# A change to a kernel

A Trainium2 kernel in Tile for eight cores. Each change is traced through the code before it is run; then its result is given, and at the end why.

## The inputs

From the reference program:

~~~python
D_MODEL = 1024
BATCH = 1
SEQ = 256
DEPTH = 1
D_FF = 2816
A_HEADS = 8
A_HEAD_DIM = 64
A_WIDTH = A_HEADS * A_HEAD_DIM
MOBA_BLOCK = 256
MOBA_TOPK = 3
Q_CHUNK = 64
G_GROUPS = 8
G_CHUNK = 128
G_WIDTH = 512
G_GROUP_DIM = G_WIDTH // G_GROUPS
IN_WIDTH = 3 * A_WIDTH + 2 * G_WIDTH
N_BRANCHES = 2
EPS = 1e-6
kernel_name = "hybrid_moba_gmlp_macaron_block"
_drawn_inputs = setup_float32
def setup_float32(seed: int = 0) -> dict:
    key = jax.random.key(0)
    ks = jax.random.split(key, 24)
    L, D = DEPTH, D_MODEL
    def w(k, shape, fan_in, mult=1.0):
        return jax.random.normal(k, shape, jnp.float32) * (mult * fan_in ** -0.5)
    def gain(k, shape):
        return 1.0 + 0.05 * jax.random.normal(k, shape, jnp.float32)
    def bias(k, shape, s=0.02):
        return s * jax.random.normal(k, shape, jnp.float32)
    return {
        "x": jax.random.normal(ks[0], (BATCH, SEQ, D), jnp.float32),
        "ffn1_norm": gain(ks[1], (L, D)),
        "ffn1_w_gate": w(ks[2], (L, D, D_FF), D),
        "ffn1_w_up": w(ks[3], (L, D, D_FF), D),
        "ffn1_w_down": w(ks[4], (L, D_FF, D), D_FF),
        "mix_norm": gain(ks[5], (L, D)),
        "w_in": w(ks[6], (L, D, IN_WIDTH), D),
        "gmlp_ln_g": gain(ks[7], (L, G_WIDTH)),
        "gmlp_ln_b": bias(ks[8], (L, G_WIDTH)),
        "gmlp_w_s": w(ks[9], (L, G_GROUPS, G_CHUNK, G_CHUNK), G_CHUNK, 0.5),
        "gmlp_b_s": 1.0 + bias(ks[10], (L, G_GROUPS, G_CHUNK), 0.05),
        "w_branch_attn": w(ks[11], (L, A_WIDTH, D), A_WIDTH),
        "w_branch_gmlp": w(ks[12], (L, G_WIDTH, D), G_WIDTH),
        "w_gate": w(ks[13], (L, D, N_BRANCHES * D), D),
        "b_gate": bias(ks[14], (L, N_BRANCHES * D)),
        "w_out": w(ks[15], (L, D, D), D),
        "ffn2_norm": gain(ks[16], (L, D)),
        "ffn2_w_gate": w(ks[17], (L, D, D_FF), D),
        "ffn2_w_up": w(ks[18], (L, D, D_FF), D),
        "ffn2_w_down": w(ks[19], (L, D_FF, D), D_FF),
        "final_norm": gain(ks[20], (D,)),
    }
def setup_float32(seed=0):
    import zlib
    import numpy as np
    out = dict(_drawn_inputs(seed))
    spreads = {}
    factors = {'gmlp_ln_g': 8.0,
     'gmlp_ln_b': 34.678,
     'gmlp_b_s': 3.592,
     'b_gate': 8.0,
     'ffn2_norm': 3.061}
    for name, (base, spread) in spreads.items():
        noise = np.random.default_rng([zlib.crc32(name.encode()), seed]).standard_normal(out[name].shape)
        drawn = base * np.exp(spread * noise) if base else spread * noise
        out[name] = __import__('jax').numpy.asarray(drawn.astype(out[name].dtype))
    for name, factor in factors.items():
        out[name] = (out[name] * factor).astype(out[name].dtype)
    return out
def setup_inputs():
    return {k: jnp.asarray(v).astype(jnp.bfloat16) for k, v in setup_float32(0).items()}
~~~

## The kernel

This version passes the check below. Lines that stand in the diff are not repeated here, as marked.

~~~python
import ml_dtypes
import numpy as np
import concourse.bass as bass
from concourse import mybir
BF = mybir.dt.bfloat16
F32 = mybir.dt.float32
I32 = mybir.dt.int32
AF = mybir.ActivationFunctionType
OP = mybir.AluOpType
AX = mybir.AxisListType
ET = mybir.EngineType
C8 = ("core_a", "core_b", "hbm")
EPS = 1e-6
P = 128
CH = (128, 128, 96)
def input_shard_spec():
    return {
        "ffn1_w_gate": (None, None, C8),
        "ffn1_w_up": (None, None, C8),
        "ffn1_w_down": (None, C8, None),
        "gmlp_ln_g": (None, C8),
        "gmlp_ln_b": (None, C8),
        "gmlp_w_s": (None, C8, None, None),
        "gmlp_b_s": (None, C8, None),
        "w_branch_attn": (None, None, C8),
        "w_branch_gmlp": (None, None, C8),
        "w_out": (None, None, C8),
        "ffn2_norm": (None, C8),
        "ffn2_w_gate": (None, None, C8),
        "ffn2_w_up": (None, None, C8),
        "ffn2_w_down": (None, None, C8),
        "final_norm": (C8,),
    }
def _consts():
    c = np.zeros((P, 400), np.float32)
    c[:, 0:128] = np.eye(P)
    for p in range(P):
        c[p, 128 + p % 16] = 0.5
    i = np.arange(P)
    c[:, 144:272] = np.where(i[None, :] <= i[:, None], 0.0, -1e30)
    c[:, 272:400] = np.where(i[None, :] >= i[:, None], 1.0, 0.0)
    return c.astype(ml_dtypes.bfloat16)
def kernel(tc, ins, outs):
    nc = tc.nc
    G = [list(range(8))]
    cst_np = _consts()
    cst1_d = nc.inline_tensor(np.ascontiguousarray(cst_np[:, 0:144]), name="cst_one")
    cst2_d = nc.inline_tensor(np.ascontiguousarray(cst_np[:, 144:400]), name="cst_two")
    with (
        tc.sbuf_pool(name="w", bufs=1) as wp,
        tc.sbuf_pool(name="s", bufs=1) as sp,
        tc.psum_pool(name="ps", bufs=8) as pp,
        tc.manual_schedule(engines={ET.PE, ET.Activation, ET.DVE, ET.SP, ET.Pool}),
    ):
        def bank(name, shape=(P, 512), dt=F32):
            return pp.tile(list(shape), dt, name=name, tag="b")
        def sb(name, shape, dt=BF):
            return sp.tile(shape, dt, name=name)
        def mm(out, lhsT, rhs, start, stop):
            nc.tensor.matmul(out, lhsT, rhs, start=start, stop=stop, skip_group_check=True)
        V, A, PL = nc.vector, nc.scalar, nc.gpsimd
        def after(ins_, on):
# ... lines 63 to 80 stand in the diff
            l = sb(name + "_l", shape, F32)
            y = sb(name + "_y", shape, F32)
            A.activation(l[:], src, AF.Ln, bias=epsc[:], scale=scale)
            A.activation(y[:], l[:], AF.Exp, scale=-0.5)
            return y
        ld = nc.sync.dma_start
        LNEXP, SILU, GELU = "natural_log_exp_and_others", "silu_and_others", "gelu_apprx_tanh_and_others"
        x_in = ins["x"][0].rearrange("(a p) d -> p a d", p=P)
        x = sb("x", [P, 2, 1024])
        c1 = sb("c1", [P, 144])
        ld(out=x[:, 0, :], in_=x_in[:, 0, :])
        A.dma_start(out=c1[:], in_=cst1_d[:, :])
        ld(out=x[:, 1, :], in_=x_in[:, 1, :])
        grow = sb("grow", [8, 128])
        A.dma_start(out=grow[:], in_=ins["ffn1_norm"][0].rearrange("(k p) -> k p", p=P))
        A.preload_act_table_set(LNEXP)
        ident, sel = c1[:, 0:128], c1[:, 128:144]
        pid = nc.partition_id()
        rows = sb("rows", [16, 128])
        V.memset(rows[:], 0.0)
# ... lines 101 to 107 stand in the diff
            for t, n in ((wg1, "ffn1_w_gate"), (wu1, "ffn1_w_up")):
                ld(out=t[:, k:k + 2, :], in_=ins[n][0, 128 * k:128 * k + 256, :].rearrange("(k p) f -> p k f", p=P))
        wd1 = wp.tile([P, 3, 1024], BF, name="wd1")
        for c in range(3):
# ... lines 112 to 157 stand in the diff
            junk = sb("junk", [P, 1024])
            junk2 = sb("junk2", [P, 1024])
# ... lines 160 to 166 stand in the diff
            g1 = sb("g1", [P, 8], F32)
# ... lines 168 to 176 stand in the diff
            A.preload_act_table_set(SILU)
            gu = [[bank(f"gu{a}{c}", (P, 2, 128)) for c in range(3)] for a in range(2)]
            def hid_mm(a, c, k, wg, wu, rhs, first, last):
# ... lines 180 to 186 stand in the diff
            dg = sb("dg", [P, 2, 128], F32)
            rxb = sb("rxb", [P, 2, 128], F32)
# ... lines 189 to 244 stand in the diff
            sq1 = sb("sq1", [P, 2, 8, 16])
            o = [bank(f"o{a}", (P, 8, 16)) for a in range(2)]
# ... lines 247 to 255 stand in the diff
                for k in range(8):
# ... lines 257 to 274 stand in the diff
            wo = wp.tile([P, 8, 128], BF, name="wo")
# ... lines 276 to 473 stand in the diff
                y_mm(1, c)
            y_out(1)
            yt = sb("yt", [P, 2], F32)
            yl = sb("yl", [P, 2], F32)
# ... lines 478 to 490 stand in the diff
~~~

## The check

Each version is built for the chip and then run in the instruction-level simulator with its race detector on. The run must end, and the outputs must be finite and agree with the reference within bounds. A version can fail by a data race, a semaphore race, a deadlock, NaN or inf, wrong values, a read of memory that it has not written, or a refusal by the build. The simulator fills memory that was never written with NaN and refuses most reads of bytes that still belong to an earlier tile. Tile gives a tile its slot at its first write; tiles of one tag take their slots in the order in which the code first writes them, while other ready work may be reordered; a deadlock over slots is found when the kernel is built.

## Change 1, to the kernel above

~~~diff
--- before.py
+++ after.py
@@ -63,18 +63,6 @@
             tc.add_manual_dep(ins_.ins, on.ins.name,
                               mybir.DependencyInfo(mybir.DependencyClass.Sync, mybir.DependencyReason.DATA),
                               reason="load order")
-        def newton(name, src, scale, eps, n):
-            v = sb(name + "_v", [P, n], F32)
-            y = sb(name + "_y", [P, n], F32)
-            t = sb(name + "_t", [P, n], F32)
-            V.tensor_scalar(v[:], src, scale, eps, OP.mult, OP.add)
-            V.tensor_scalar(y[:].bitcast(I32), v[:].bitcast(I32), -0.5, float(0x5F1FFFF9), OP.mult, OP.add)
-            c = 0.703952253
-            for b, e in ((c * 2.38924456, -c), (1.5, -0.5)):
-                V.tensor_tensor(t[:], y[:], y[:], OP.mult)
-                V.scalar_tensor_tensor(t[:], t[:], e, v[:], OP.mult, OP.mult)
-                V.scalar_tensor_tensor(y[:], t[:], b, y[:], OP.add, OP.mult)
-            return y
         epsc = sb("epsc", [P, 1], F32)
         V.memset(epsc[:], EPS)
         def lnexp(name, src, scale, shape, bias=None):
@@ -101,7 +89,9 @@
         PL.dma_start(out=rows[0:8], in_=ins["mix_norm"][0].rearrange("(k p) -> k p", p=P))
         PL.dma_start(out=rows[8:9], in_=ins["ffn2_norm"][0:1, :])
         PL.dma_start(out=rows[9:11], in_=ins["b_gate"][0].rearrange("(j f) -> j f", j=2)[:, bass.ds(pid * 128, 128)])
-        PL.dma_start(out=rows[11:12], in_=ins["gmlp_b_s"][0])
+        PL.dma_start(out=rows[11:12, 0:64], in_=ins["gmlp_ln_g"][0:1, :])
+        bsr = sb("bsr", [1, 128])
+        PL.dma_start(out=bsr[:], in_=ins["gmlp_b_s"][0])
         wg1 = wp.tile([P, 8, 352], BF, name="wg1")
         wu1 = wp.tile([P, 8, 352], BF, name="wu1")
         for k in range(0, 8, 2):
@@ -112,46 +102,55 @@
             ld(out=wd1[0:CH[c], c, :], in_=ins["ffn1_w_down"][0, 128 * c:128 * c + CH[c], :])
         xo = sb("xo", [16, 2, 1024])
         ld(out=xo[:], in_=ins["x"][0].rearrange("(a p) d -> p a d", p=P)[bass.ds(pid * 16, 16)])
+        ws = sb("ws", [P, P])
+        ld(out=ws[:], in_=ins["gmlp_w_s"][0, 0])
         c2 = sb("c2", [P, 256])
         ld(out=c2[:], in_=cst2_d[:, :])
         caus, triu = c2[:, 0:128], c2[:, 128:256]
-        ws = sb("ws", [P, P])
-        ld(out=ws[:], in_=ins["gmlp_w_s"][0, 0])
+        lnb = sb("lnb", [P, 64])
+        ld(out=lnb[:], in_=ins["gmlp_ln_b"][0:1, :].broadcast_to([P, 64]))
         win = wp.tile([P, 8, 5, 64], BF, name="win")
-        for j, src in ((3, 0), (4, 1), (2, 4), (0, 2), (1, 3)):
+        for j, src in ((2, 4), (0, 2), (1, 3), (3, 0), (4, 1)):
             ld(out=win[:, :, j, :],
                in_=ins["w_in"][0].rearrange("(k p) (j f) -> p k j f", p=P, j=5)[:, :, src, bass.ds(pid * 64, 64)])
-        r1 = [sb(f"r1{a}", [P, 1024]) for a in range(2)]
-        nT = sb("nT", [P, 2, 8, 16, 8])
+        r1 = [[sb(f"r1{a}{h}", [P, 512]) for h in range(2)] for a in range(2)]
+        nT = [sb(f"nT{a}", [P, 8, 16, 8]) for a in range(2)]
         h1o = sb("h1o", [P, 2, 8, 16], F32)
-        stA = sb("stA", [P, 8, 12], F32)
-        cA = sb("cA", [P, 2, 8, 128])
-        mA = sb("mA", [P, 2, 8, 128])
-        hA = sb("hA", [P, 2, 8, 128])
-        sqA = sb("sqA", [P, 2, 8], F32)
-        HA = sb("HA", [P, 2, 3, 8, 128])
-        yA = sb("yA", [P, 2, 8, 128])
-        ysA = sb("ysA", [P, 2, 8], F32)
-        shared = [*r1, nT, h1o, stA, cA, mA, hA, sqA, HA, yA, ysA]
+        stA = [sb(f"stA{a}", [P, 8, 6], F32) for a in range(2)]
+        cAa = sb("cAa", [64, 8, 256])
+        cAg = [sb(f"cAg{a}", [P, 8, 128]) for a in range(2)]
+        mA = [sb(f"mA{a}", [P, 8, 128]) for a in range(2)]
+        hA = [sb(f"hA{a}", [P, 8, 128]) for a in range(2)]
+        sqA = [sb(f"sqA{a}", [P, 8], F32) for a in range(2)]
+        HA = [[sb(f"HA{a}{c}", [P, 8, 128]) for c in range(3)] for a in range(2)]
+        yA = [sb(f"yA{a}", [P, 8, 128]) for a in range(2)]
+        ysA = [sb(f"ysA{a}", [P, 8], F32) for a in range(2)]
+        shared = [*r1[0], *r1[1], *nT, h1o, *stA, cAa, *cAg, *mA, *hA, *sqA, *HA[0], *HA[1], *yA, *ysA]
+        wz = sb("wz", [P, 512])
+        V.memset(wz[:], 0.0)
         ones_b = sb("ones_b", [P, P])
         V.memset(ones_b[:], 1.0 / 1024)
         ones_f = sb("ones_f", [P, P], F32)
         V.memset(ones_f[:], 1.0)
         one_c = sb("one_c", [P, 1])
         V.memset(one_c[:], 1.0)
-        wz = sb("wz", [P, 512])
-        V.memset(wz[:], 0.0)
+        one_r = sb("one_r", [1, 64])
+        V.memset(one_r[:], 1.0)
+        epl = sb("epl", [P, 1], F32)
+        V.memset(epl[:], EPS * 128)
+        lnh = sb("lnh", [P, 1], F32)
+        V.memset(lnh[:], float(np.log(0.5)))
         def warm(n, name):
             b = bank(name)
             for _ in range(n):
                 mm(b[:], wz[:, 0:128], wz[:], True, True)
-        with tc.collective(replica_groups=G, shared_outs=[t[:] for t in shared], sems=25) as cc:
+        with tc.collective(replica_groups=G, shared_outs=[t[:] for t in shared], sems=29) as cc:
             sems = iter(cc.sems)
             def bcast(out, in_, acq, **kw):
                 s = next(sems)
                 inc = cc.remote_dma_broadcast_einops(out, in_, remote_sem=s, **kw)
                 cc.wait_inc(s, inc, acquire=[acq])
-            warm(6, "wm0")
+            warm(4, "wm0")
             hT1 = sb("hT1", [P, 2, 3, 128])
             xT = sb("xT", [P, 8, 256])
             ss = sb("ss", [P, 2], F32)
@@ -160,7 +159,7 @@
             tp = [bank(f"tp{i}", (P, 4, 256), BF) for i in range(2)]
             for a in range(2):
                 for k in range(8):
-                    nc.tensor.transpose(tp[k // 4][:, k % 4, 128 * a:128 * a + 128], x[:, a, 128 * k:128 * k + 128], ident)
+                    nc.tensor.transpose(tp[k % 2][:, k // 2, 128 * a:128 * a + 128], x[:, a, 128 * k:128 * k + 128], ident)
                 if a == 0:
                     gps = bank("gps", (P, 8), BF)
                     nc.tensor.transpose(gps[:], grow[:], ident[0:8, 0:8])
@@ -168,9 +167,9 @@
             V.tensor_copy(g1[:], gps[:])
             for k in range(8):
                 if k % 2:
-                    V.tensor_scalar(xT[:, k, :], tp[k // 4][:, k % 4, :], g1[:, k:k + 1], None, OP.mult)
+                    V.tensor_scalar(xT[:, k, :], tp[k % 2][:, k // 2, :], g1[:, k:k + 1], None, OP.mult)
                 else:
-                    A.activation(xT[:, k, :], tp[k // 4][:, k % 4, :], AF.Copy, scale=g1[:, k:k + 1])
+                    A.activation(xT[:, k, :], tp[k % 2][:, k // 2, :], AF.Copy, scale=g1[:, k:k + 1])
             A.activation(junk[:], x[:, 0, :], AF.Square, accum_out=ss[:, 0:1])
             V.scalar_tensor_tensor(junk2[:], x[:, 1, :], 1.0, x[:, 1, :], OP.mult, OP.mult, accum_out=ss[:, 1:2])
             rx = lnexp("rx", ss[:], 1.0 / 1024, [P, 2])
@@ -180,7 +179,7 @@
                 m = CH[c]
                 for j, w in enumerate((wg, wu)):
                     mm(gu[a][c][0:m, j, :], w[:, k, 128 * c:128 * c + m], rhs, first and j == 0, last)
-            for k in range(4):
+            for k in range(6):
                 for a in range(2):
                     for c in range(3):
                         hid_mm(a, c, k, wg1, wu1, xT[:, k, 128 * a:128 * a + 128], k == 0, False)
@@ -189,56 +188,62 @@
             rb = bank("rb", (P, 2, 128))
             for a in range(2):
                 V.tensor_scalar(dg[:, a], ident, rx[:, a:a + 1], None, OP.mult)
-            for a in range(2):
-                mm(rb[:, a], ones_f[:], dg[:, a], True, True)
-            V.tensor_copy(rxb[:], rb[:])
             gsx = sb("gsx", [P, 2, 3, 128], F32)
             sgx = sb("sgx", [P, 2, 3, 128])
             p1 = sb("p1", [P, 2, 1024])
-            def down(a):
-                for h in range(2):
-                    d = bank(f"d{a}{h}")
-                    for c in range(3):
-                        m = CH[c]
-                        mm(d[:], hT1[0:m, a, c, :], wd1[0:m, c, 512 * h:512 * h + 512], c == 0, c == 2)
-                    if h == 0:
-                        A.activation(p1[:, a, 0:512], d[:], AF.Copy, scale=rx[:, a:a + 1])
-                    else:
-                        V.tensor_scalar(p1[:, a, 512:1024], d[:], rx[:, a:a + 1], None, OP.mult)
-                bcast(r1[a][:], p1[:, a, :], r1[a][:], rearrange="R (S p) f -> S (R p) f")
+            for a in range(2):
+                for c in range(3):
+                    for k in range(6, 8):
+                        hid_mm(a, c, k, wg1, wu1, xT[:, k, 128 * a:128 * a + 128], False, k == 7)
+                    if (a, c) == (0, 0):
+                        for b in range(2):
+                            mm(rb[:, b], ones_f[:], dg[:, b], True, True)
+                        V.tensor_copy(rxb[:], rb[:])
             for a in range(2):
                 for c in range(3):
                     m = CH[c]
-                    for k in range(4, 8):
-                        hid_mm(a, c, k, wg1, wu1, xT[:, k, 128 * a:128 * a + 128], False, k == 7)
                     V.tensor_tensor(gsx[0:m, a, c], gu[a][c][0:m, 0, :], rxb[0:m, a], OP.mult)
                     A.activation(sgx[0:m, a, c], gsx[0:m, a, c], AF.Silu)
-                    V.tensor_tensor(hT1[0:m, a, c], gu[a][c][0:m, 1, :], sgx[0:m, a, c], OP.mult)
-            for a in range(2):
-                down(a)
+                    if c:
+                        V.tensor_tensor(hT1[0:CH[c - 1], a, c - 1], gu[a][c - 1][0:CH[c - 1], 1, :], sgx[0:CH[c - 1], a, c - 1], OP.mult)
+                V.tensor_tensor(hT1[0:CH[2], a, 2], gu[a][2][0:CH[2], 1, :], sgx[0:CH[2], a, 2], OP.mult)
+            ev = None
+            for a in range(2):
+                for h in range(2):
+                    d = [bank(f"d{a}{h}{i}", (P, 256)) for i in range(2)]
+                    for i in range(2):
+                        for c in range(3):
+                            m = CH[c]
+                            o_ = 512 * h + 256 * i
+                            mm(d[i][:], hT1[0:m, a, c, :], wd1[0:m, c, o_:o_ + 256], c == 0, c == 2)
+                    A.activation(p1[:, a, 512 * h:512 * h + 256], d[0][:], AF.Copy, scale=rx[:, a:a + 1])
+                    e = V.tensor_scalar(p1[:, a, 512 * h + 256:512 * h + 512], d[1][:], rx[:, a:a + 1], None, OP.mult)
+                    if (a, h) == (1, 0):
+                        ev = e
+                    bcast(r1[a][h][:], p1[:, a, 512 * h:512 * h + 512], r1[a][h][:], rearrange="R (S p) f -> S (R p) f")
             A.preload_act_table_set(LNEXP)
+            wgt = wp.tile([P, 8, 2, 128], BF, name="wgt")
+            def ld_gate(j, k):
+                return ld(out=wgt[:, k:k + 4, j, :],
+                          in_=ins["w_gate"][0, 128 * k:128 * k + 512].rearrange("(k p) (j f) -> p k j f", p=P, j=2)[:, :, j, bass.ds(pid * 128, 128)])
+            after(ld_gate(0, 0), ev)
+            ld_gate(0, 4)
             rps = bank("rps", (P, 16), BF)
             nc.tensor.transpose(rps[:], rows[:], ident[0:16, 0:16])
             cols = sb("cols", [P, 16], F32)
             V.tensor_copy(cols[:], rps[:])
             hb = sb("hb", [P, 2], F32)
             V.tensor_scalar(hb[:], cols[:, 9:11], 0.5, None, OP.mult)
-            lng = sb("lng", [P, 64])
-            lnb = sb("lnb", [P, 64])
-            PL.dma_start(out=lng[:], in_=ins["gmlp_ln_g"][0:1, :].broadcast_to([P, 64]))
-            PL.dma_start(out=lnb[:], in_=ins["gmlp_ln_b"][0:1, :].broadcast_to([P, 64]))
-            gf = sb("gf", [P, 128])
-            PL.dma_start(out=gf[:], in_=ins["final_norm"].rearrange("(o f) -> o f", o=1).broadcast_to([P, 128]))
+            g2h = sb("g2h", [P, 1], F32)
+            V.tensor_scalar(g2h[:], cols[:, 8:9], 0.5, None, OP.mult)
+            idf = sb("idf", [P, P], F32)
+            V.tensor_copy(idf[:], ident)
+            id2 = sb("id2", [P, P], F32)
+            V.tensor_scalar(id2[:], ident, 2.0, None, OP.mult)
             wsT = sb("wsT", [P, P])
             wtp = bank("wtp", (P, P), BF)
             nc.tensor.transpose(wtp[:], ws[:], ident)
             V.tensor_tensor(wsT[:], wtp[:], triu, OP.mult)
-            rwp = bank("rwp", (P, 1))
-            mm(rwp[:], wsT[:], one_c[:], True, True)
-            rw = sb("rw", [P, 1], F32)
-            V.tensor_copy(rw[:], rwp[:])
-            bc = sb("bc", [P, 64], F32)
-            V.tensor_scalar(bc[:], lnb[:], rw[:], cols[:, 11:12], OP.mult, OP.add)
             h1 = sb("h1", [P, 2, 8, 16], F32)
             h1g = sb("h1g", [P, 2, 8, 16], F32)
             n1 = sb("n1", [P, 2, 16, 8])
@@ -247,9 +252,15 @@
             for a in range(2):
                 for k in range(8):
                     mm(o[a][:, k, :], xo[:, a, 128 * k:128 * k + 128], ident[0:16, 0:16], k == 0, False)
-            for a in range(2):
-                for k in range(8):
-                    mm(o[a][:, k, :], r1[a][:, 128 * k:128 * k + 128], sel, False, True)
+            bcp = bank("bcp", (64, P))
+            mm(bcp[:], lnb[:], wsT[:], True, False)
+            mm(bcp[:], one_r[:], bsr[:], False, True)
+            bcT = sb("bcT", [P, P], F32)
+            V.tensor_copy(bcT[0:64], bcp[:])
+            gate2 = None
+            for a in range(2):
+                for k in range(8):
+                    mm(o[a][:, k, :], r1[a][k // 4][:, 128 * (k % 4):128 * (k % 4) + 128], sel, False, True)
                 A.activation(sq1[:, a], o[a][:], AF.Square)
                 V.tensor_copy(h1[:, a], o[a][:])
                 ms = bank(f"ms{a}", (P, 16))
@@ -257,18 +268,17 @@
                     mm(ms[:], ones_b[:], sq1[:, a, k, :], k == 0, k == 7)
                 V.tensor_tensor(h1g[:, a], h1[:, a], cols[:, 0:8].unsqueeze(2).to_broadcast([P, 8, 16]), OP.mult)
                 rsb = lnexp(f"rsb{a}", ms[:], 1.0, [P, 16])
-                V.tensor_tensor(n1[:, a].rearrange("p t k -> p k t"), h1g[:, a],
-                                rsb[:].unsqueeze(1).to_broadcast([P, 8, 16]), OP.mult)
-                bcast(nT[:, a].rearrange("p r t k -> p r (t k)"), n1[:, a].rearrange("p t k -> p (t k)"), nT[:, a],
+                gate2 = V.tensor_tensor(n1[:, a].rearrange("p t k -> p k t"), h1g[:, a],
+                                        rsb[:].unsqueeze(1).to_broadcast([P, 8, 16]), OP.mult)
+                bcast(nT[a][:].rearrange("p r t k -> p r (t k)"), n1[:, a].rearrange("p t k -> p (t k)"), nT[a][:],
                       repeat="R p f -> S p R f")
+                warm(2, f"wma{a}")
             A.preload_act_table_set(GELU)
             for a in range(2):
                 bcast(h1o[:, a], h1[:, a], h1o[:, a], rearrange="R p S t -> S p R t")
-            wgt = wp.tile([P, 8, 2, 128], BF, name="wgt")
-            for j in range(2):
-                for k in range(0, 8, 4):
-                    ld(out=wgt[:, k:k + 4, j, :],
-                       in_=ins["w_gate"][0, 128 * k:128 * k + 512].rearrange("(k p) (j f) -> p k j f", p=P, j=2)[:, :, j, bass.ds(pid * 128, 128)])
+            warm(3, "wmb")
+            after(ld_gate(1, 0), gate2)
+            ld_gate(1, 4)
             wb = wp.tile([P, 8, 128], BF, name="wb")
             ld(out=wb[0:64], in_=ins["w_branch_attn"][0].rearrange("(r p) f -> p r f", p=64))
             ld(out=wb[64:128], in_=ins["w_branch_gmlp"][0].rearrange("(r p) f -> p r f", p=64))
@@ -276,198 +286,245 @@
             ld(out=wo[:], in_=ins["w_out"][0].rearrange("(k p) f -> p k f", p=P))
             wg2 = wp.tile([P, 8, 352], BF, name="wg2")
             wu2 = wp.tile([P, 8, 352], BF, name="wu2")
-            for k in range(0, 8, 2):
-                for t, n in ((wg2, "ffn2_w_gate"), (wu2, "ffn2_w_up")):
-                    ld(out=t[:, k:k + 2, :], in_=ins[n][0, 128 * k:128 * k + 256, :].rearrange("(k p) f -> p k f", p=P))
-            wd2 = wp.tile([P, 8, 3, 128], BF, name="wd2")
-            for c in range(3):
-                ld(out=wd2[0:CH[c], :, c, :],
-                   in_=ins["ffn2_w_down"][0].rearrange("(r q) f -> q r f", r=8)[128 * c:128 * c + CH[c]])
+            def ld_ffn2(k):
+                return [ld(out=t[:, k:k + 2, :], in_=ins[n][0, 128 * k:128 * k + 256, :].rearrange("(k p) f -> p k f", p=P))
+                        for t, n in ((wg2, "ffn2_w_gate"), (wu2, "ffn2_w_up"))]
             def nTk(a, k):
-                return nT[:, a].rearrange("p r t k -> p (r t) k")[:, :, k]
-            nTb = nT[:].rearrange("p a r t k -> p (a r t) k")
+                return nT[a][:].rearrange("p r t k -> p (r t) k")[:, :, k]
             vt = sb("vt", [P, 2, 64])
             uv = sb("uv", [P, 2, 128], F32)
             st = sb("st", [P, 2, 6], F32)
             qT = sb("qT", [64, 256])
             kT = sb("kT", [64, 256])
-            for a in range(2):
-                z1 = bank(f"z1{a}")
-                for k in range(8):
-                    mm(z1[:, 0:192], nTk(a, k), win[:, k, 0:3, :], k == 0, k == 7)
-                A.activation(uv[:, a, 64:128], z1[:, 128:192], AF.Gelu_apprx_tanh)
-                A.activation(uv[:, a, 0:64], z1[:, 64:128], AF.Gelu_apprx_tanh)
-                V.bn_stats(st[:, a, :], uv[:, a, 64:128])
-                qk = bank(f"qk{a}", (P, 128))
-                for k in range(8):
-                    mm(qk[:], win[:, k, 3:5, :], nTk(a, k), k == 0, k == 7)
-                V.tensor_copy(kT[:, 128 * a:128 * a + 128], qk[64:128, :])
-                A.activation(qT[:, 128 * a:128 * a + 128], qk[0:64, :], AF.Copy, scale=0.125)
-                V.tensor_copy(vt[:, a, :], z1[:, 0:64])
-            bcast(stA[:], st[:].rearrange("p a s -> p (a s)"), stA[:], repeat="R p f -> S p R f")
-            gu_ = sb("gu_", [P, 2, 64], F32)
-            bu = sb("bu", [P, 2, 64], F32)
-            for a in range(2):
-                PL.tensor_tensor(gu_[:, a], uv[:, a, 0:64], lng[:], OP.mult)
-                PL.tensor_tensor(bu[:, a], uv[:, a, 0:64], bc[:], OP.mult)
-            A.preload_act_table_set(LNEXP)
-            cat = sb("cat", [P, 2, 128])
             nmx = sb("nmx", [P, 2], F32)
             rsum = sb("rsum", [P, 2], F32)
             pr = sb("pr", [P, 2, 256])
+            prn = sb("prn", [P, 2, 256])
             prT = sb("prT", [P, 2, 2, 128])
             tg = sb("tg", [P, 2, 256], F32)
+            z1, qk = [None, None], [None, None]
+            for a in range(2):
+                z1[a] = bank(f"z1{a}")
+                for k in range(8):
+                    mm(z1[a][:, 0:192], nTk(a, k), win[:, k, 0:3, :], k == 0, k == 7)
+                A.activation(uv[:, a, 64:128], z1[a][:, 128:192], AF.Gelu_apprx_tanh)
+                A.activation(uv[:, a, 0:64], z1[a][:, 64:128], AF.Gelu_apprx_tanh)
+                V.bn_stats(st[:, a, :], uv[:, a, 64:128])
+                bcast(stA[a][:], st[:, a], stA[a][:], repeat="R p f -> S p R f")
+                qk[a] = bank(f"qk{a}", (P, 128))
+                for k in range(8):
+                    mm(qk[a][:], win[:, k, 3:5, :], nTk(a, k), k == 0, k == 7)
+                V.tensor_copy(kT[:, 128 * a:128 * a + 128], qk[a][64:128, :])
+                V.tensor_scalar(qT[:, 128 * a:128 * a + 128], qk[a][0:64, :], 0.125, None, OP.mult)
+            A.preload_act_table_set(LNEXP)
             gp = [bank(f"gp{j}", (P, 256)) for j in range(2)]
-            def gate_mm(j, k0, k1):
-                for k in range(k0, k1):
-                    mm(gp[j][:], wgt[:, k, j, :], nTb[:, :, k], k == 0, k == 7)
-            for a in range(2):
+            def gate_mm(j, a):
+                for k in range(8):
+                    mm(gp[j][:, 128 * a:128 * a + 128], wgt[:, k, j, :], nTk(a, k), k == 0 and a == 0, k == 7 and a == 1)
+            s = [None, None]
+            def scores(a):
                 n = 128 * (a + 1)
-                s = bank(f"s{a}")
+                s[a] = bank(f"s{a}")
+                mm(s[a][:, 128 * a:n], ident, caus, True, False)
                 for b in range(a + 1):
-                    mm(s[:, 128 * b:128 * b + 128], qT[:, 128 * a:n], kT[:, 128 * b:128 * b + 128], b == 0, b < a)
-                mm(s[:, 128 * a:n], ident, caus, False, True)
-                V.reduce_max(nmx[:, a:a + 1], s[:, 0:n], AX.X, negate=True)
-                A.activation(pr[:, a, 0:n], s[:, 0:n], AF.Exp, bias=nmx[:, a:a + 1], accum_out=rsum[:, a:a + 1])
-            gate_mm(0, 0, 8)
+                    mm(s[a][:, 128 * b:128 * b + 128], qT[:, 128 * a:n], kT[:, 128 * b:128 * b + 128], False, b == a)
+                V.reduce_max(nmx[:, a:a + 1], s[a][:, 0:n], AX.X, negate=True)
+                A.activation(pr[:, a, 0:n], s[a][:, 0:n], AF.Exp, bias=nmx[:, a:a + 1], accum_out=rsum[:, a:a + 1])
+            scores(0)
+            gate_mm(0, 0)
+            scores(1)
+            uT = sb("uT", [64, 2, 128], F32)
+            utp = bank("utp", (64, 2, 128))
+            for a in range(2):
+                mm(utp[:, a], uv[:, a, 0:64], idf[:], True, True)
+            gate_mm(0, 1)
+            mv = sb("mv", [P, 2, 2], F32)
+            for a in range(2):
+                V.bn_aggr(mv[:, a], stA[a][:])
+            vr = lnexp("vr", mv[:, :, 1], 1.0, [P, 2])
+            cT = sb("cT", [P, 2, 128])
+            catT = sb("catT", [64, 256])
+            vh = sb("vh", [P, 2, 64])
+            tmp = sb("tmp", [64, 2, 128], F32)
             ptp = [None, None]
-            for a in range(2):
+            def probs(a):
+                n = 128 * (a + 1)
+                V.reciprocal(rsum[:, a:a + 1], rsum[:, a:a + 1])
+                V.tensor_scalar(prn[:, a, 0:n], pr[:, a, 0:n], rsum[:, a:a + 1], None, OP.mult)
                 ptp[a] = bank(f"ptp{a}", (P, 2, 128), BF)
                 for b in range(a + 1):
-                    nc.tensor.transpose(ptp[a][:, b, :], pr[:, a, 128 * b:128 * b + 128], ident)
-                V.tensor_copy(prT[:, a, 0:a + 1, :], ptp[a][:, 0:a + 1, :])
-                V.reciprocal(rsum[:, a:a + 1], rsum[:, a:a + 1])
-                if a == 0:
-                    gate_mm(1, 0, 4)
-            gate_mm(1, 4, 8)
-            mv = sb("mv", [P, 2, 2], F32)
-            for a in range(2):
-                V.bn_aggr(mv[:, a], stA[:, :, 6 * a:6 * a + 6])
-            vr = lnexp("vr", mv[:, :, 1], 1.0, [P, 2])
-            vh = sb("vh", [P, 2, 64])
-            cT = sb("cT", [P, 2, 128])
-            tmp = sb("tmp", [P, 2, 64], F32)
+                    nc.tensor.transpose(ptp[a][:, b, :], prn[:, a, 128 * b:128 * b + 128], ident)
+            for a in range(2):
+                V.tensor_copy(vt[:, a, :], z1[a][:, 0:64])
+            V.tensor_copy(uT[:], utp[:])
+            probs(0)
+            V.tensor_copy(prT[:, 0, 0:1, :], ptp[0][:, 0:1, :])
+            probs(1)
+            gate_mm(1, 0)
             for a in range(2):
                 V.tensor_scalar(vh[:, a], uv[:, a, 64:128], mv[:, a, 0:1], vr[:, a:a + 1], OP.subtract, OP.mult)
-            for a in range(2):
-                av = bank(f"av{a}", (P, 64))
+            V.tensor_copy(prT[:, 1], ptp[1][:])
+            mx = [None, None]
+            av = bank("av", (64, 2, 128))
+            for a in range(2):
+                mx[a] = bank(f"mx{a}", (64, 128))
+                mm(mx[a][:], vh[:, a], wsT[:], True, True)
+            for a in range(2):
                 for b in range(a + 1):
-                    mm(av[:], prT[:, a, b, :], vt[:, b, :], b == 0, b == a)
-                A.activation(cat[:, a, 0:64], av[:], AF.Copy, scale=rsum[:, a:a + 1])
-                mx = bank(f"mx{a}", (P, 64))
-                mm(mx[:], wsT[:], vh[:, a], True, True)
-                V.tensor_tensor(tmp[:, a], mx[:], gu_[:, a], OP.mult)
-                V.tensor_tensor(cat[:, a, 64:128], tmp[:, a], bu[:, a], OP.add)
-            for a in range(2):
-                ctp = bank(f"ctp{a}", (P, P), BF)
-                nc.tensor.transpose(ctp[:], cat[:, a, :], ident)
-                V.tensor_copy(cT[:, a, :], ctp[:])
-                bcast(cA[:, a], cT[:, a, :], cA[:, a], repeat="R p f -> S p R f")
+                    mm(av[:, a], vt[:, b, :], prT[:, a, b, :], b == 0 and a == 0, b == a)
+            A.copy(catT[:], av[:].rearrange("p a t -> p (a t)"))
+            bcast(cAa[:], catT[:], cAa[:], repeat="R p f -> S p R f")
+            gm = None
+            for a in range(2):
+                V.scalar_tensor_tensor(tmp[:, a], mx[a][:], cols[0:64, 11:12], bcT[0:64], OP.mult, OP.add)
+                gm = V.tensor_tensor(cT[64:128, a], tmp[:, a], uT[:, a], OP.mult)
+                bcast(cAg[a][64:128], cT[64:128, a], cAg[a][64:128], repeat="R p f -> S p R f")
+            gate_mm(1, 1)
             A.preload_act_table_set(SILU)
             for j in range(2):
                 A.activation(tg[:, j, :], gp[j][:], AF.Tanh, bias=hb[:, j:j + 1], scale=0.5)
-            warm(4, "wm1")
+            after(ld_ffn2(0)[0], gm)
+            ld_ffn2(2)
             m1 = sb("m1", [P, 2, 128], F32)
             m2 = sb("m2", [P, 2, 128], F32)
             mT = sb("mT", [P, 2, 128])
-            for a in range(2):
-                ya = bank(f"ya{a}", (P, 128))
+            op = [bank(f"op{a}", (P, 128)) for a in range(2)]
+            warm(4, "wm1")
+            for a in range(2):
+                mm(op[a][:], id2[:], h1o[:, a].rearrange("p r t -> p (r t)"), True, False)
+            ya = bank("ya", (P, 256))
+            for r in range(8):
+                mm(ya[:], wb[0:64, r, :], cAa[:, r, :], r == 0, r == 7)
+            V.scalar_tensor_tensor(m1[:].rearrange("p a t -> p (a t)"), tg[:, 0, :], 1.0, ya[:], OP.add, OP.mult)
+            for a in range(2):
                 yg = bank(f"yg{a}", (P, 128))
                 for r in range(8):
-                    mm(ya[:], wb[0:64, r, :], cA[0:64, a, r, :], r == 0, r == 7)
-                    mm(yg[:], wb[64:128, r, :], cA[64:128, a, r, :], r == 0, r == 7)
-                V.scalar_tensor_tensor(m1[:, a], tg[:, 0, 128 * a:128 * a + 128], 1.0, ya[:], OP.add, OP.mult)
+                    mm(yg[:], wb[64:128, r, :], cAg[a][64:128, r, :], r == 0, r == 7)
                 V.scalar_tensor_tensor(m2[:, a], tg[:, 1, 128 * a:128 * a + 128], 1.0, yg[:], OP.add, OP.mult)
-                V.tensor_tensor(mT[:, a], m1[:, a], m2[:, a], OP.add)
-                bcast(mA[:, a], mT[:, a], mA[:, a], repeat="R p f -> S p R f")
-            warm(4, "wm2")
-            id2 = sb("id2", [P, P], F32)
-            V.tensor_scalar(id2[:], ident, 2.0, None, OP.mult)
+                gt = V.tensor_tensor(mT[:, a], m1[:, a], m2[:, a], OP.add)
+                bcast(mA[a][:], mT[:, a], mA[a][:], repeat="R p f -> S p R f")
+            after(ld_ffn2(4)[0], gt)
+            ld_ffn2(6)
+            warm(5, "wm2")
             h2 = sb("h2", [P, 2, 128], F32)
             h2g = sb("h2g", [P, 2, 128])
             sq2 = sb("sq2", [P, 2, 128])
             sqc = sb("sqc", [P, 2], F32)
             h2t = sb("h2t", [P, 2, 128], F32)
-            h2tp = bank("h2tp", (P, 2, 128))
-            for a in range(2):
-                op = bank(f"op{a}", (P, 128))
+            for a in range(2):
                 for r in range(8):
-                    mm(op[:], wo[:, r, :], mA[:, a, r, :], r == 0, r == 7)
-                V.scalar_tensor_tensor(h2[:, a], op[:], 0.5, h1o[:, a].rearrange("p r t -> p (r t)"), OP.mult, OP.add)
-                V.tensor_scalar(h2g[:, a], h2[:, a], cols[:, 8:9], None, OP.mult)
-                bcast(hA[:, a], h2g[:, a], hA[:, a], repeat="R p f -> S p R f")
-                A.activation(sq2[:, a], h2[:, a], AF.Square)
+                    mm(op[a][:], wo[:, r, :], mA[a][:, r, :], False, r == 7)
+                hg = V.tensor_scalar(h2g[:, a], op[a][:], g2h[:], None, OP.mult)
+                bcast(hA[a][:], h2g[:, a], hA[a][:], repeat="R p f -> S p R f")
+                A.activation(sq2[:, a], op[a][:], AF.Square, scale=0.5)
                 sps = bank(f"sps{a}", (P, 1))
                 mm(sps[:], sq2[:, a], one_c[:], True, True)
-                A.copy(sqc[:, a:a + 1], sps[:])
-                bcast(sqA[:, a], sqc[:, a:a + 1], sqA[:, a], repeat="R p f -> S p (R f)")
-            for a in range(2):
-                mm(h2tp[:, a], h2[:, a], id2[:], True, True)
-            V.tensor_copy(h2t[:], h2tp[:])
-            warm(3, "wm3")
+                A.activation(sqc[:, a:a + 1], sps[:], AF.Identity, bias=epl[:])
+                bcast(sqA[a][:], sqc[:, a:a + 1], sqA[a][:], repeat="R p f -> S p (R f)")
+            for a in range(2):
+                A.activation(h2[:, a], op[a][:], AF.Copy, scale=0.5)
+            wd2 = wp.tile([P, 8, 3, 128], BF, name="wd2")
+            wd2_in = ins["ffn2_w_down"][0].rearrange("(r q) f -> q r f", r=8)
+            for q in range(2):
+                e = ld(out=wd2[:, 4 * q:4 * q + 4, 0:2, :],
+                       in_=wd2_in[0:256, 4 * q:4 * q + 4].rearrange("(p c) r f -> p r c f", c=2))
+                if q == 0:
+                    after(e, hg)
+            ld(out=wd2[0:96, :, 2, :], in_=wd2_in[256:352])
+            gf = sb("gf", [P, 128])
+            ld(out=gf[:], in_=ins["final_norm"].rearrange("(o f) -> o f", o=1).broadcast_to([P, 128]))
+            warm(2, "wm3")
             r2b = sb("r2b", [P, 2, 128], F32)
-            r2 = [None, None]
-            sqt = sb("sqt", [P, 2], F32)
+            r2y = sb("r2y", [P, 2], F32)
+            r2s = sb("r2s", [P, 2], F32)
+            r2t = sb("r2t", [P, 2], F32)
+            rb2 = bank("rb2", (P, 2, 128))
             def r2_chain(a):
-                V.tensor_reduce(sqt[:, a:a + 1], sqA[:, a], AX.X, OP.add)
-                r2[a] = newton(f"rc{a}", sqt[:, a:a + 1], 1.0 / 1024, EPS, 1)
-                V.tensor_scalar(dg[:, a], ident, r2[a][:], None, OP.mult)
+                v, y, t = r2s[:, a:a + 1], r2y[:, a:a + 1], r2t[:, a:a + 1]
+                yield V.tensor_reduce(v, sqA[a][:], AX.X, OP.add)
+                yield V.tensor_scalar(y.bitcast(I32), v.bitcast(I32), -0.5, float(0x5F3759DF), OP.mult, OP.add)
+                for c in (-3.0, -12.0):
+                    yield V.scalar_tensor_tensor(t, y, v, y, OP.mult, OP.mult)
+                    yield V.scalar_tensor_tensor(y, t, c, y, OP.add, OP.mult)
             def r2_mm(a):
-                rb2 = bank(f"rb2{a}", (P, 128))
-                mm(rb2[:], ones_f[:], dg[:, a], True, True)
-                V.tensor_copy(r2b[:, a], rb2[:])
+                mm(rb2[:, a], r2y[:, a:a + 1].to_broadcast([P, P]), idf[:], True, True)
+            def r2_out(a):
+                V.tensor_scalar(r2b[:, a], rb2[:, a], 2.0, None, OP.mult)
             hid = sb("hid", [P, 2, 3, 128])
             gs = sb("gs", [P, 2, 3, 128], F32)
             sg2 = sb("sg2", [P, 2, 3, 128])
             y = [None, None]
             gg = {}
+            def wcol(w, k, c):
+                return w[:, k, c:256:2] if c < 2 else w[:, k, 256:352]
             def hid2(a, c):
                 m = CH[c]
                 b = gg[a, c] = bank(f"gg{a}{c}", (P, 2, 128))
                 for j, w in enumerate((wg2, wu2)):
                     for k in range(8):
-                        mm(b[0:m, j, :], w[:, k, 128 * c:128 * c + m], hA[:, a, k, :], k == 0 and j == 0, k == 7)
-            def hid2_out(a, c):
+                        mm(b[0:m, j, :], wcol(w, k, c), hA[a][:, k, :], k == 0 and j == 0, k == 7)
+            def gs_(a, c):
                 m = CH[c]
-                b = gg[a, c]
-                V.tensor_tensor(gs[0:m, a, c], b[0:m, 0, :], r2b[0:m, a], OP.mult)
+                V.tensor_tensor(gs[0:m, a, c], gg[a, c][0:m, 0, :], r2b[0:m, a], OP.mult)
                 A.activation(sg2[0:m, a, c], gs[0:m, a, c], AF.Silu)
-                V.tensor_tensor(hid[0:m, a, c], b[0:m, 1, :], sg2[0:m, a, c], OP.mult)
-                bcast(HA[0:m, a, c], hid[0:m, a, c], HA[0:m, a, c], repeat="R p f -> S p R f")
+            def hid_(a, c):
+                m = CH[c]
+                V.tensor_tensor(hid[0:m, a, c], gg[a, c][0:m, 1, :], sg2[0:m, a, c], OP.mult)
+                bcast(HA[a][c][0:m], hid[0:m, a, c], HA[a][c][0:m], repeat="R p f -> S p R f")
             def y_mm(a, c):
                 if c == 0:
                     y[a] = bank(f"y{a}", (P, 128))
                 m = CH[c]
                 for r in range(8):
-                    mm(y[a][:], HA[0:m, a, c, r, :], wd2[0:m, r, c, :], c == 0 and r == 0, c == 2 and r == 7)
+                    mm(y[a][:], HA[a][c][0:m, r, :], wd2[0:m, r, c, :], c == 0 and r == 0, c == 2 and r == 7)
             ysq = sb("ysq", [P, 2], F32)
             yf = sb("yf", [P, 2, 128], F32)
             yg_ = sb("yg_", [P, 2, 128])
+            r2f = sb("r2f", [P, 2], F32)
             def y_out(a):
-                V.scalar_tensor_tensor(yf[:, a], y[a][:], r2[a][:], h2t[:, a], OP.mult, OP.add)
+                V.scalar_tensor_tensor(yf[:, a], y[a][:], r2f[:, a:a + 1], h2t[:, a], OP.mult, OP.add)
                 A.activation(junk[:, 0:128], yf[:, a], AF.Square, accum_out=ysq[:, a:a + 1])
                 V.tensor_tensor(yg_[:, a], yf[:, a], gf[:], OP.mult)
-                bcast(ysA[:, a], ysq[:, a:a + 1], ysA[:, a], repeat="R p f -> S p (R f)")
-                bcast(yA[:, a], yg_[:, a], yA[:, a], repeat="R p f -> S p R f")
-            r2_chain(0)
+                bcast(ysA[a][:], ysq[:, a:a + 1], ysA[a][:], repeat="R p f -> S p (R f)")
+                bcast(yA[a][:], yg_[:, a], yA[a][:], repeat="R p f -> S p R f")
+            ch0, ch1 = r2_chain(0), r2_chain(1)
+            for _ in ch0:
+                pass
             hid2(0, 0)
+            h2tp = bank("h2tp", (P, 2, 128))
+            for a in range(2):
+                mm(h2tp[:, a], h2[:, a], id2[:], True, True)
+            A.copy(h2t[:], h2tp[:])
+            hid2(0, 1)
             r2_mm(0)
-            hid2_out(0, 0)
-            hid2(0, 1)
-            hid2_out(0, 1)
-            r2_chain(1)
             hid2(0, 2)
-            hid2_out(0, 2)
+            next(ch1), next(ch1)
+            r2_out(0)
+            gs_(0, 0)
+            next(ch1)
+            gs_(0, 1)
+            next(ch1)
+            hid_(0, 0)
+            next(ch1)
+            gs_(0, 2)
+            next(ch1)
+            hid_(0, 1)
             hid2(1, 0)
             r2_mm(1)
-            hid2_out(1, 0)
+            hid2(1, 1)
+            r2_out(1)
+            hid_(0, 2)
+            V.tensor_scalar(r2f[:], r2y[:], 2.0, None, OP.mult)
+            gs_(1, 0)
             y_mm(0, 0)
-            hid2(1, 1)
-            hid2_out(1, 1)
+            hid2(1, 2)
+            gs_(1, 1)
+            hid_(1, 0)
+            gs_(1, 2)
+            hid_(1, 1)
+            hid_(1, 2)
+            A.preload_act_table_set(LNEXP)
             y_mm(0, 1)
-            hid2(1, 2)
-            hid2_out(1, 2)
-            A.preload_act_table_set(LNEXP)
             y_mm(0, 2)
             y_out(0)
             for c in range(3):
@@ -478,13 +535,11 @@
             yr = sb("yr", [P, 2], F32)
             ot = sb("ot", [P, 2, 1024])
             ov = outs[0][0].rearrange("(a p) d -> p a d", p=P)
-            lnh = sb("lnh", [P, 1], F32)
-            V.memset(lnh[:], float(np.log(0.5)))
-            for a in range(2):
-                V.tensor_reduce(yt[:, a:a + 1], ysA[:, a], AX.X, OP.add)
+            for a in range(2):
+                V.tensor_reduce(yt[:, a:a + 1], ysA[a][:], AX.X, OP.add)
                 A.activation(yl[:, a:a + 1], yt[:, a:a + 1], AF.Ln, bias=epsc[:], scale=0.25 / 1024)
                 A.activation(yr[:, a:a + 1], yl[:, a:a + 1], AF.Exp, bias=lnh[:], scale=-0.5)
-                yv = yA[:, a].rearrange("p r f -> p (r f)")
+                yv = yA[a][:].rearrange("p r f -> p (r f)")
                 for h in range(2):
                     V.tensor_scalar(ot[:, a, 512 * h:512 * h + 512], yv[:, 512 * h:512 * h + 512], yr[:, a:a + 1], None, OP.mult)
-                    (nc.sync if h == 0 else nc.sync).dma_start(out=ov[:, a, 512 * h:512 * h + 512], in_=ot[:, a, 512 * h:512 * h + 512])
+                    (nc.sync if h == 0 else A).dma_start(out=ov[:, a, 512 * h:512 * h + 512], in_=ot[:, a, 512 * h:512 * h + 512])
~~~

### Trace

1. Hunks in order.
- `newton` goes. `rows[11:12, 0:64]` now takes `gmlp_ln_g`, and a new `bsr` takes `gmlp_b_s`.
- The load order changes. `r1`, `nT`, `stA`, `mA`, `hA`, `sqA`, `HA`, `yA`, `ysA` become separate tiles, and `cA` becomes `cAa` and `cAg`. New constants are `one_r`, `epl`, `lnh`; `sems` goes from 25 to 29.
- `tp` is indexed by `k % 2`. FFN1 runs k 0..5, then 6..7. `down` becomes eight 256-column banks and four broadcasts.
- `ld_gate` and other loads get `after`. `g2h`, `idf`, `id2`, `bcp`, `bcT` are new.
- Attention and gMLP outputs are produced transposed. `gate_mm` is split by token half.
- The residual is folded into `op`. A new rsqrt, interleaved column weights and a reordered FFN2 follow. One output DMA half moves to `A`.

2. Does `next(sems)` run out? The broadcasts are r1 4, nT 2, h1o 2, stA 2, cAa 1, cAg 2, mA 2, hA 2, sqA 2, HA 6, ysA 2, yA 2. The sum is 29, which equals `sems=29`. Each semaphore serves one broadcast, so no wait can be met by another transfer's increments.

3. Row data. `V.memset(rows[:], 0.0)` covers columns 64:128 of row 11 and rows 12..15. After the transpose `cols[0:64, 11:12]` holds the gain per feature, and the only read of column 11 is `cols[0:64, 11:12]`. No unwritten byte is read.

4. FFN1. `tp[k % 2][:, k // 2, ...]` visits slots 0..3 of each bank, and readers use the same index. For `gu[0][0]`, k=0 j=0 has start and clears the bank bits. j=1 then overwrites its own columns because its bits are clear, as the Trainium skill's PSUM page states for `first_mm`. k=1..5 and later 6, 7 accumulate. `rb` has its own bank. `hT1` for c=0, 1 is written one trip later and c=2 after the loop, all before the `d` matmuls. The eight `d` pieces cover columns 512h+256i, and `p1` is filled in the same ranges.

5. `r1[a][k // 4][:, 128 * (k % 4)...]`: k=0 gives half 0 column 0, k=5 gives half 1 column 128, k=7 gives half 1 column 384. These are the original columns. `o[a]` is opened by the k=0 `xo` matmul only, so the later `start=False` additions land on set bits. The intervening `bcp` is another bank.

6. gMLP algebra. `bcp` = sum over s of `lnb[s,f] * wsT[s,t]`, plus `one_r` times `bsr[t]`. `mx[a]` = sum over s of `vh[s,f] * wsT[s,t]`. Then `tmp` = mx·gain + bcT, and `cT` = tmp·uT. That is u times (W·(v̂g+b)+b_s), which the old `bc` and `gu_` split computed. `uT` comes from F32 `uv` against F32 `idf`, so dtypes agree. The write to `cT[64:128, a]` reads two SBUF inputs both starting at partition 0, so the quadrant hazard does not arise; the output crosses from 0 to 64, the mirror of the kept copy of `qk[64:128, :]` into `kT`.

7. Scores. For a=1 the mask matmul opens `s1` on columns 128:256. b=0 overwrites 0:128 because its bits are clear; b=1 accumulates onto the mask. For a=0 the single product adds to the mask. `av`: a=0 opens the bank, a=1 b=0 overwrites clear columns 128:256, b=1 adds. `gp[j]`: a=1 k=0 likewise overwrites. `prn` is normalised before transposition, so no later scale is missing.

8. Could PSUM slots deadlock? First-write order around attention is z10, qk0, z11, qk1, s0, gp0, s1, utp, ptp0, ptp1, gp1, mx0, mx1, av. `gp0` is read only by the later Tanh, after `av`. If slots rotated strictly, `av` would take `gp0`'s place, eight tiles earlier. The old order gp0, ptp0, gp1, ptp1, av0, mx0, av1, mx1, ctp0 had the same distance with Tanh after `ctp0`, and it built, but there Tanh did not wait for `ctp0`, so its building does not decide it; likely a free slot is taken instead. At `av` at most gp0, gp1, mx0, mx1, av and the two ptp are live: seven.

9. Tail slots. Order: gg00, h2tp, gg01, rb2, gg02, gg10, gg11, y0, gg12, y1. `hid_(0, 0)` and `hid_(0, 1)` free two banks before `hid2(1, 0)`; `r2_out(1)` frees `rb2`. The live count stays under eight. `r2_mm(1)` writes the bank that `r2_out(0)` reads, but both are one tile, whose same-bank accesses on two engines are ordered. `op[a]`, read by both V and A, is ordered the same way.

10. Residual. `op` = 2·h1 + wo·m, with F32 `id2` against F32 `h1o`. Half of it is the old h2. `g2h` carries the 0.5, and Square uses scale 0.5.

11. Rsqrt. Each core adds 128·EPS, eight add 1024·EPS, so v = 1024(mean+eps). After the bit guess y0, c=-3 gives (t-3)y0 = -2y1. Next t is four times its true value, and (4t-12)(-2y1) = 16y2. Both `r2b` and `r2f` multiply by 2, giving 32/√v, which is right. `r2_chain` yields 2+4 = 6 times. `ch1` is advanced two, then four times, so it is complete before `r2_mm(1)`. `r2_mm` gives r2y[n] in column n, the token axis. Its stationary operand has step 0; the skill's TensorE page bounds column steps only for Fast Weight Load, which excludes fp32.

12. Hidden index. `w[:, k, c:256:2]` puts hidden 2p+c on partition p. `"(p c) r f -> p r c f"` puts row 2p+c of `wd2_in` at the same p, c. c=2 uses 256+p on both sides, 96 rows. For q=0, 1 ranks 0..3 and 4..7 are loaded.

13. Do the `after` edges close a cycle on the SP queue? `ev`, `gate2`, `gm`, `gt` and `hg` are all created earlier in program order than the load they hold. Every remote wait also has its source earlier on every core: `y_mm(0, 0)` follows `hid_(0, 0)`, and the `id2` matmuls follow the `h1o` broadcast. No cycle.

14. Final norm. yf = y·r2f + 2·h2ᵀ; `scale=0.25 / 1024` and `lnh` are unchanged, and `lnh` is set earlier. The output DMA from `A` is a plain store from SBUF.

15. Forecast. The riskiest new accesses are the shared banks `av` and `gp[j]`, closed by `b == 0 and a == 0` and `k == 0 and a == 0`, and the rescaled Newton step, closed by the two factors of 2. The residual doubt is builder acceptance of the step-0 fp32 stationary operand. No fault was found, so the version should pass.

Verdict before the run: it passes the check (chance of passing: 85 in 100).

### Result

The version passed the check.

## Why change 1 passed

A near version read memory that it had not written, or went out of bounds:

~~~text
concourse.bass_interp.WorkerFailure: Worker process crashed during simulation: 1 (exit code 1), 2 (exit code 1), 3 (exit code 1), 4 (exit code 1), 5 (exit code 1), 6 (exit code 1), 7 (exit code 1), 8 (exit code 1)
Worker 1 raised RuntimeError: Attempt to read data for psum tensor rb_330 (id: 11) accessed memory that's potentially conflicting with
- tp1_214 (line 56, id: 3)
(The other workers' errors are in this exception's `raised`, and on stderr.)
~~~

From that version to this one:

~~~diff
--- before.py
+++ after.py
@@ -189,5 +189,4 @@
             for a in range(2):
                 V.tensor_scalar(dg[:, a], ident, rx[:, a:a + 1], None, OP.mult)
-            V.tensor_copy(rxb[:], rb[:])
             gsx = sb("gsx", [P, 2, 3, 128], F32)
             sgx = sb("sgx", [P, 2, 3, 128])
@@ -200,4 +199,5 @@
                         for b in range(2):
                             mm(rb[:, b], ones_f[:], dg[:, b], True, True)
+                        V.tensor_copy(rxb[:], rb[:])
             for a in range(2):
                 for c in range(3):
@@ -499,7 +499,4 @@
             r2_mm(0)
             hid2(0, 2)
-            hid2(1, 0)
-            r2_mm(1)
-            hid2(1, 1)
             next(ch1), next(ch1)
             r2_out(0)
@@ -513,4 +510,7 @@
             next(ch1)
             hid_(0, 1)
+            hid2(1, 0)
+            r2_mm(1)
+            hid2(1, 1)
             r2_out(1)
             hid_(0, 2)
~~~

`rxb` could most easily have broken. The change moves the two `rb` matmuls into the FFN1 tail loop, under `if (a, c) == (0, 0)`, so its reader must move with them. In this version `V.tensor_copy(rxb[:], rb[:])` follows `mm(rb[:, b], ones_f[:], dg[:, b], True, True)` for both `b`, inside the same branch. Both halves of `rb` are therefore written before they are read, and `gsx` reads `rxb` only in the later loop.

The near version left the copy straight after the `dg` loop, ahead of the matmuls. The deciding rule comes from the check's text and the message: a tile owns its slot from its first write, and most reads of bytes still held by another tile, this copy's among them, are refused. The message names `rb_330`, read while conflicting with `tp1_214`. That is the copy reading `rb` before any matmul wrote it; that its bank was last `tp1`'s is what the message shows. It is the only `rb` read printed. In the kernel before the change, the matmuls stood directly above the copy.

The diff's second move mends a separate fault that the printed message does not mention: the near version called `r2_mm(1)` before any step of `ch1`, so that matmul read `r2y[:, 1:2]` before it was written. In this version `ch1` yields six instructions, two plus four are taken, and `r2_mm(1)` follows.

The trace in hindsight. The forecast was right. Steps 2, 7 and 11 closed the counts, shared banks and rescaled Newton step; recounted, 29 broadcasts, six yields and 16·2 = 32 hold. The trace missed the place that the near run exposes: step 4 says only "`rb` has its own bank" and never sets the copy into `rxb` against the matmuls that fill `rb`.

Step 1 is false in "New constants are `one_r`, `epl`, `lnh`" and in listing `id2` among names that "are new": `lnh` and `id2` already existed and were moved earlier.

Step 8's "a free slot is taken instead" was marked only as likely; neither the old kernel building nor a printed line showed it. The pass settles the builder's acceptance of the step-0 fp32 stationary operand and of the slot order; it says nothing of the chip.

To carry over. When a change moves the matmuls that fill a PSUM tile into a later loop, check that every copy out of that tile moves behind them, since a read before the tile's first write can meet an earlier tile's bytes.
